# A change to a kernel

A Trainium2 kernel in Tile for eight cores. Each change is traced through the code before it is run; then its result is given, and at the end why.

## The inputs

From the reference program:

~~~python
D_MODEL = 1024
BATCH = 1
SEQ = 2048
DEPTH = 1
N_META = 16
RWKV_WIDTH = D_MODEL // 2
HEAD_DIM = 64
RWKV_HEADS = RWKV_WIDTH // HEAD_DIM
W_LORA = 64
A_LORA = 64
G_LORA = 128
RWKV_PROJ = 3 * RWKV_WIDTH + W_LORA + A_LORA + G_LORA
RWKV_SPLITS = [RWKV_WIDTH, 2 * RWKV_WIDTH, 3 * RWKV_WIDTH, 3 * RWKV_WIDTH + W_LORA, 3 * RWKV_WIDTH + W_LORA + A_LORA]
GN_EPS = 64e-5
S5_WIDTH = D_MODEL // 2
S5_GROUP = 16
S5_GROUPS = S5_WIDTH // S5_GROUP
S5_STATE = 64
N_BRANCH = 2
PROJ_WIDTH = RWKV_PROJ + S5_WIDTH + N_BRANCH * D_MODEL
D_FF = 2816
CONV_W = 3
RMS_EPS = 1e-6
kernel_name = "rwkv7_s5_gated_hybrid_block"
~~~

The reference program's inputs, by name, type and shape, before any split over the cores:

~~~text
x: bfloat16 [1, 2048, 1024]
meta_tokens: bfloat16 [16, 1024]
norm_mix_pre: bfloat16 [1, 1024]
norm_mix_post: bfloat16 [1, 1024]
w_in: bfloat16 [1, 1024, 4352]
rwkv_shift_mu: bfloat16 [1, 1792]
rwkv_w0: bfloat16 [1, 512]
rwkv_w_up: bfloat16 [1, 64, 512]
rwkv_a0: bfloat16 [1, 512]
rwkv_a_up: bfloat16 [1, 64, 512]
rwkv_g_up: bfloat16 [1, 128, 512]
rwkv_k_k: bfloat16 [1, 512]
rwkv_k_a: bfloat16 [1, 512]
rwkv_r_k: bfloat16 [1, 8, 64]
rwkv_ln_gain: bfloat16 [1, 512]
rwkv_ln_bias: bfloat16 [1, 512]
rwkv_w_branch: bfloat16 [1, 512, 1024]
s5_lambda_re: bfloat16 [1, 32, 64]
s5_lambda_im: bfloat16 [1, 32, 64]
s5_log_dt: bfloat16 [1, 32]
s5_b_re: bfloat16 [1, 32, 64, 16]
s5_b_im: bfloat16 [1, 32, 64, 16]
s5_c_re: bfloat16 [1, 32, 16, 64]
s5_c_im: bfloat16 [1, 32, 16, 64]
s5_d: bfloat16 [1, 512]
s5_w_glu: bfloat16 [1, 512, 2048]
w_out: bfloat16 [1, 1024, 1024]
norm_ffn_pre: bfloat16 [1, 1024]
norm_ffn_post: bfloat16 [1, 1024]
ffn_w_up: bfloat16 [1, 1024, 5632]
ffn_conv_w: bfloat16 [1, 3, 2816]
ffn_conv_b: bfloat16 [1, 2816]
ffn_w_down: bfloat16 [1, 2816, 1024]
~~~

## The kernel

This version passes the check below. Parts that the changes do not touch are left out, as marked.

~~~python
import contextlib
import numpy as np
import ml_dtypes
from concourse import bass, mybir
from concourse.kernels.custom_comms.mesh import tile_mesh_allgather_device, tile_mesh_alltoall_device
F32 = mybir.dt.float32
BF = mybir.dt.bfloat16
ACT = mybir.ActivationFunctionType
OP = mybir.AluOpType
KAPPA = float(np.exp(-0.5) / 2)
NJ = 34
NC5 = 258
GROUPS = [list(range(8))]
DBG = None
def input_shard_spec():
    a = ("core_a", "core_b", "hbm")
    return {
        "s5_lambda_re": (None, a, None),
        "s5_lambda_im": (None, a, None),
        "s5_log_dt": (None, a),
        "s5_b_re": (None, a, None, None),
        "s5_b_im": (None, a, None, None),
        "s5_c_re": (None, a, None, None),
        "s5_c_im": (None, a, None, None),
        "s5_d": (None, a),
    }
def const_tables():
    p = np.arange(128)[:, None]
    f = np.arange(128)[None, :]
    dec = np.exp(-KAPPA * (f - p))
    cols = {}
    cols["ident"] = np.eye(128)
    cols["blk"] = ((p // 64) == (f // 64)) * 1.0
    cols["mba"] = np.where(p < f, np.exp(-KAPPA * (f - p - 1)), 0)
    cols["mbr"] = np.where(p <= f, dec, 0)
    cols["mka"] = cols["mba"]
    cols["mkr"] = cols["mbr"]
    cols["mn"] = cols["mba"].T
    for l in range(1, 7):
        cols["l%d" % l] = (((p >> l) == (f >> l)) & (((p >> (l - 1)) & 1) == 1) & (((f >> (l - 1)) & 1) == 0)) * 1.0
    cols["l1u"] = cols["l1"].T
    cols["drow"] = np.broadcast_to(np.exp(-KAPPA * (f + 1)), (128, 128))
    perm = np.zeros((128, 128))
    perm[(np.arange(128) + 64) % 128, np.arange(128)] = 1
    cols["perm"] = perm
    names = list(cols)
    tab = np.concatenate([cols[n] for n in names], 1).astype(ml_dtypes.bfloat16)
    t = np.arange(128)
    re = (t < 64)
    small = {
        "akt": np.exp(-KAPPA * t),
        "bkl": np.exp(-KAPPA * (127 - t)),
        "off0": np.where(re, 0.25, 0.0), "off1": np.where(re, 0.5, 0.25),
        "off2": np.where(re, 0.25, 0.5), "off3": np.where(re, 0.5, 0.75),
        "sgn": np.where(re, 1.0, -1.0),
    }
    sn = list(small)
    pw = np.zeros((4, 9))
    pw[0, :8] = pw[1, :8] = np.arange(7, -1, -1)
    pw[2] = pw[3] = np.arange(9)
    stab = np.concatenate([np.stack([small[n] for n in sn], 1), np.broadcast_to(pw.reshape(1, 36), (128, 36)),
                           np.broadcast_to(np.arange(259)[None, :], (128, 259))], 1).astype(np.float32)
    pc = np.zeros((8, 128, 2), np.float32)
    pc[0, :, 0] = 1.0
    pc[1:, :, 1] = 1.0
    return names, tab, sn, stab, pc
def kernel(tc, ins, outs):
    nc = tc.nc
    V, S, G, T = nc.vector, nc.scalar, nc.gpsimd, nc.tensor
    names, tab_np, sn, stab_np, pc_np = const_tables()
    tab_d = nc.inline_tensor(tab_np, name="ctab")
    stab_d = nc.inline_tensor(stab_np, name="stab")
    pc_d = nc.inline_tensor(pc_np, name="pctab")
    pid = nc.sync.partition_id()
    pidv = nc.vector.partition_id()
    es = contextlib.ExitStack()
    with es:
        cp = es.enter_context(tc.sbuf_pool(name="const", bufs=1))
        wp = es.enter_context(tc.sbuf_pool(name="w", bufs=1))
        ap_ = es.enter_context(tc.sbuf_pool(name="act", bufs=1))
        tp = es.enter_context(tc.sbuf_pool(name="tmp", bufs=2))
        e_s5t = contextlib.ExitStack()
        s5t = e_s5t.enter_context(tc.sbuf_pool(name="s5t", bufs=1))
        e_n1 = contextlib.ExitStack()
        n1 = e_n1.enter_context(tc.sbuf_pool(name="n1", bufs=1))
        e_s5 = contextlib.ExitStack()
        s5p = e_s5.enter_context(tc.sbuf_pool(name="s5m", bufs=1, side="right"))
        e_rp = contextlib.ExitStack()
        rp = e_rp.enter_context(tc.sbuf_pool(name="rwkv", bufs=1, side="right"))
        e_pr = contextlib.ExitStack()
        pp = es.enter_context(tc.psum_pool(name="ps", bufs=5))
        dp = es.enter_context(tc.tile_pool(name="dram", bufs=1, space=bass.MemoryType.DRAM))
        es.enter_context(nc.allow_low_precision(reason="bf16"))
        def ps(dt=F32, n=512):
            return pp.tile([128, n], dt, name="ps", tag="ps", bufs=5)
        def pf(dt=F32, n=512):
            return pp.tile([128, n], dt, name="pf", tag="pf", bufs=2)
        def pg_(dt=F32, n=512):
            return pp.tile([128, n], dt, name="pg", tag="pg", bufs=1)
        def dbg(name, ap):
            if DBG is not None:
                DBG(nc, name, ap)
        x = ins["x"][0]
        xm = [n1.tile([128, 1024], BF, name="xm%d" % i) for i in range(2)]
        xb = n1.tile([17, 2, 1024], BF, name="xb")
        xh = n1.tile([17, 1024], BF, name="xh")
        idb = cp.tile([128, 128], BF, name="idb")
        tb = cp.tile([128, tab_np.shape[1]], BF, name="tb")
        st = cp.tile([128, stab_np.shape[1]], F32, name="st")
        V.memset(xb[0:1, 0, :], 0.0)
        nc.scalar.dma_start(out=xb[1:17, 0, :], in_=ins["meta_tokens"][:, :])
        nc.sync.dma_start(out=xm[0][:], in_=x[bass.ds(pid * 256, 128), :])
        nc.sync.dma_start(out=xm[1][:], in_=x[bass.ds(pid * 256 + 128, 128), :])
        nc.sync.dma_start(out=xb[:, 1, :], in_=x[bass.ds(((pid + 7) % 8) * 256 + 239, 17), :])
        nc.scalar.dma_start(out=idb[:], in_=tab_d[:, 0:128])
        nc.sync.dma_start(out=st[:, 0:len(sn) + 36], in_=stab_d[:, 0:len(sn) + 36])
        C = {n: tb[:, 128 * i:128 * i + 128] for i, n in enumerate(names)}
        SC = {n: st[:, i:i + 1] for i, n in enumerate(sn)}
        o_ = len(sn)
        PW = st[:, o_:o_ + 36]
        jrow = st[:, o_ + 36:o_ + 295]
        i_mba = names.index("mba")
        mask512 = tb[:, 128 * i_mba:128 * i_mba + 512]
        ident = idb[:]
        w8 = {}
        def wload(name, dram_ap, nk, cols, eng=None):
            t = wp.tile([128, 4096], BF, name="w8", tag="w8", bufs=4)
            v = t[:, 0:nk * cols].rearrange("p (k c) -> p k c", k=nk)
            (eng or nc.sync).dma_start(out=v, in_=dram_ap.rearrange("(k p) c -> p k c", p=128))
            w8[name] = v
            return v
        w_in = ins["w_in"][0]
        sx = s5_load_lambda(nc, ins, s5t)
        rows0 = cp.tile([128, 128], BF, name="rows0")
        rows1 = cp.tile([128, 128], BF, name="rows1")
        rows2 = cp.tile([128, 128], BF, name="rows2")
        G.memset(rows0[:], 0.0)
        G.memset(rows2[:], 0.0)
        G.memset(rows1[:], 0.0)
        off = {}
        for rt_, params in ((rows0, [("gpre", "norm_mix_pre", 8, nc.scalar), ("mu", "rwkv_shift_mu", 14, nc.scalar), ("w0", "rwkv_w0", 4, nc.sync), ("a0", "rwkv_a0", 4, nc.sync)]),
                            (rows2, [("kk", "rwkv_k_k", 4, G), ("ka", "rwkv_k_a", 4, G), ("rk", "rwkv_r_k", 4, G), ("lg", "rwkv_ln_gain", 4, G), ("lb", "rwkv_ln_bias", 4, G),
                                     ("gmp", "norm_mix_post", 8, G), ("gfp", "norm_ffn_pre", 8, G)])):
            r0 = 0
            for nm, key, n, eng in params:
                src = ins[key][0]
                if nm == "rk":
                    src = src.rearrange("(t a) k -> t (a k)", t=4)
                else:
                    src = src.rearrange("(t c) -> t c", c=128)
                eng.dma_start(out=rt_[r0:r0 + n, :], in_=src)
                off[nm] = (rt_ is rows2, r0)
                r0 += n
        ones = cp.tile([128, 128], BF, name="ones")
        V.memset(ones[:], 1.0)
        wup = cp.tile([128, 512], BF, name="wup")
        aup = cp.tile([128, 512], BF, name="aup")
        gup = cp.tile([128, 512], BF, name="gup")
        V.memset(wup[64:128, :], 0.0)
        V.memset(aup[0:64, :], 0.0)
        nc.sync.dma_start(out=wup[0:64, :], in_=ins["rwkv_w_up"][0])
        nc.sync.dma_start(out=aup[64:128, :], in_=ins["rwkv_a_up"][0])
        wload("lora", w_in[:, 1536:1792], 8, 256)
        nc.sync.dma_start(out=jrow, in_=stab_d[:, o_ + 36:o_ + 295])
        wload("k", w_in[:, 512:1024], 8, 512)
        wload("r", w_in[:, 0:512], 8, 512)
        nc.sync.dma_start(out=tb[:], in_=tab_d[:, :])
        wload("v", w_in[:, 1024:1536], 8, 512)
        wload("u", w_in[:, 1792:2304], 8, 512)
        wload("g0", w_in[:, 2304:2816], 8, 512)
        nc.sync.dma_start(out=gup[:], in_=ins["rwkv_g_up"][0])
        nc.sync.dma_start(out=rows1[0:66, :], in_=ins["ffn_conv_w"][0].rearrange("w (t c) -> (w t) c", c=128))
        nc.sync.dma_start(out=rows1[66:88, :], in_=ins["ffn_conv_b"][0].rearrange("(t c) -> t c", c=128))
        PD = cp.tile([128, 40], F32, name="PD")
        V.memset(PD[:, 30:31], 1e-6)
# ... lines 176 to 178 left out
        hnT = ap_.tile([128, 8, 273], BF, name="hnT")
        hT = ap_.tile([128, 8, 258], BF, name="hT")
        ss = n1.tile([128, 3], F32, name="ss")
        V.memset(ss[:], 1.0)
        wrm = n1.tile([128, 1], F32, name="wrm")
        S.activation(wrm[:], PD[:, 30:31], ACT.Sqrt)
        hns = [n1.tile([128, 1024], BF, name="hn%d" % i) for i in range(3)]
# ... lines 186 to 201 left out
        P0 = cp.tile([128, 128], F32, name="P0")
# ... lines 203 to 205 left out
        def par(nm, i):
            return pars(nm, i, 1)
        def pars(nm, i, n):
            b, o = off[nm]
            return P0[:, 64 * b + o + i:64 * b + o + i + n]
        for i, k1 in ((0, 8), (2, 8), (1, 4)):
            xt, n, c0 = tiles[i]
# ... lines 213 to 220 left out
        def proj(w, m, c0=0, c1=273, ps=ps):
            pt = ps()
            for k in range(8):
                T.matmul(pt[:, 0:c1 - c0], w[:, k, 128 * m:128 * m + 128], hnT[:, k, c0:c1], start=k == 0, stop=k == 7)
            return pt
        def shift(pt, mi, out, n=272):
            q = tp.tile([128, 272], F32, name="q")
            S.activation(q[:, 0:n], pt[:, 1:1 + n], ACT.Copy, scale=PD[:, mi:mi + 1])
            V.scalar_tensor_tensor(out, pt[:, 0:n], par("mu", mi), q[:, 0:n], OP.mult, OP.add)
        zb1 = s5t.tile([128, 2], F32, name="zb1")
# ... lines 231 to 233 left out
        wa = rp.tile([128, 272], BF, name="wa")
        gd = rp.tile([128, 272], BF, name="gd")
# ... lines 236 to 245 left out
        SEG = [(0, 128, 0), (128, 128, 129), (256, 16, 258)]
        thw = pr.tile([128, 4, 275], F32, name="thw", tag="fA")
        G.memset(thw[:], 0.0)
        rst = pr.tile([128, 4, 275], F32, name="rst", tag="fB")
        G.memset(rst[:], 1.0)
        for (_, _, q0) in SEG:
            G.memset(rst[:, :, q0:q0 + 1], 0.0)
        tha = pr.tile([128, 4, 272], BF, name="tha")
# ... lines 254 to 262 left out
        cw = pr.tile([128, 4, 275], F32, name="cw")
        V.tensor_tensor_scan(cw.rearrange("p m t -> p (m t)"), rst.rearrange("p m t -> p (m t)"), thw.rearrange("p m t -> p (m t)"), 0.0, OP.mult, OP.add)
        Ew = pr.tile([128, 4, 275], F32, name="Ew", tag="fB")
        Ei = pr.tile([128, 4, 275], F32, name="Ei", tag="fA")
# ... lines 267 to 273 left out
        blk2 = cp.tile([128, 2], BF, name="blk2")
        V.tensor_copy(blk2[:], C["blk"].rearrange("p (h x) -> p h x", x=64)[:, :, 0])
        zer = cp.tile([128, 128], BF, name="zer")
        V.memset(zer[:], 0.0)
        blk2k = cp.tile([128, 4, 2], BF, name="blk2k")
        kk2 = cp.tile([128, 4], F32, name="kk2")
        V.tensor_tensor(kk2[:], pars("kk", 0, 4), pars("kk", 0, 4), OP.mult)
        V.tensor_tensor(blk2k[:], blk2.unsqueeze(1).to_broadcast([128, 4, 2]), kk2.unsqueeze(2).to_broadcast([128, 4, 2]), OP.mult)
        kr_ = pr.tile([128, 4, 272], BF, name="kr_")
        vv = rp.tile([128, 4, 272], BF, name="vv")
        rr = pr.tile([128, 4, 272], BF, name="rr")
        for m in range(4):
            shift(proj(w8["k"], m), 4 + m, kr_[:, m, :])
        kkn = pr.tile([128, 4, 272], BF, name="kkn")
        kst = ps()
        for m in range(4):
            sq = pr.tile([128, 272], BF, name="kksq", bufs=4)
# ... lines 291 to 293 left out
        nr = pr.tile([128, 24], F32, name="nr")
# ... lines 295 to 298 left out
        nrb = pr.tile([128, 24], BF, name="nrb")
# ... lines 300 to 309 left out
        kp = pr.tile([128, 4, 272], BF, name="kp")
        bb = pr.tile([128, 4, 272], BF, name="bb")
# ... lines 312 to 321 left out
        AR, BK, RT, BKH = [], [], [], []
        dec = rp.tile([128, 2, 4], F32, name="dec")
        for ci, (t0, L, q0) in enumerate(SEG):
            ar = rp.tile([128, 4, 2, L], BF, name="ar%d" % ci)
            bk = rp.tile([128, 4, 2, L], BF, name="bk%d" % ci)
            V.scalar_tensor_tensor(ar[:, :, 0, :], kkn[:, :, t0:t0 + L], -1.0, Ew[:, :, q0:q0 + L], OP.mult, OP.mult)
            V.tensor_tensor(bk[:, :, 0, :], bb[:, :, t0:t0 + L], Ei[:, :, q0 + 1:q0 + 1 + L], OP.mult)
            V.tensor_tensor(ar[:, :, 1, :], rr[:, :, t0:t0 + L], Ew[:, :, q0 + 1:q0 + 1 + L], OP.mult)
            (V if ci == 0 else G).tensor_tensor(bk[:, :, 1, :], kp[:, :, t0:t0 + L], Ei[:, :, q0 + 1:q0 + 1 + L], OP.mult)
            AR.append(ar)
            BK.append(bk)
            rt = rp.tile([128, 4, L], BF, name="rt%d" % ci)
            G.tensor_tensor(rt[:], ar[:, :, 1, :], C["drow"][:, 0:L].unsqueeze(1).to_broadcast([128, 4, L]), OP.mult)
            RT.append(rt)
            if ci < 2:
                V.tensor_copy(dec[:, ci, :], Ew[:, :, q0 + 128])
                bh = rp.tile([128, 4, 2, 128], BF, name="bh%d" % ci)
# ... lines 339 to 343 left out
        for i, (xt, n, c0) in enumerate(tiles):
# ... lines 345 to 348 left out
            if i == 2:
                S.copy(hT[:, :, 0:2], pv_[:, :, 15:17])
            else:
                S.copy(hT[:, :, c0 - 15:c0 - 15 + n], pv_[:, :, 0:n])
        us = s5p.tile([128, 4, 8, NJ], BF, name="us", tag="s1")
# ... lines 354 to 356 left out
        u_d = dp.tile([512, 272], BF, name="u_d")
        nc.sync.dma_start(out=u_d.rearrange("(m p) x -> p m x", p=128), in_=us.rearrange("p m s j -> p m (s j)"))
        U5 = s5p.tile([128, 32, NJ], BF, name="U5", tag="s2")
        for s_ in range(8):
            nc.sync.dma_start(out=U5[16 * s_:16 * s_ + 16], in_=u_d.rearrange("(g h) (s j) -> s h g j", h=16, s=8)[s_])
        wload("g1", w_in[:, 2816:3328], 8, 512)
        wload("g2", w_in[:, 3328:3840], 8, 512)
        UA = s5p.tile([128, 8, 4, NJ], BF, name="UA", tag="s3")
        tile_mesh_alltoall_device(tc, UA.rearrange("p r g j -> p r (g j)"), U5.rearrange("p (r g) j -> p r (g j)", g=4), replica_groups=GROUPS)
        Cmat = cp.tile([128, 128], BF, name="Cmat")
        V.scalar_tensor_tensor(Cmat[:], C["blk"], -1.0 / 64, ident, OP.mult, OP.add)
        bon = rp.tile([128, 4, 258], BF, name="bon")
        rks = []
        for m in range(4):
            rk = tp.tile([128, 258], BF, name="rkp", tag="b1", bufs=4)
            V.scalar_tensor_tensor(rk[:], rr[:, m, 14:272], par("rk", m), kp[:, m, 14:272], OP.mult, OP.mult)
            rks.append(rk)
        gates = ap_.tile([128, 16, 258], BF, name="gates")
        def gate_unit(j):
            pt = proj(w8["g%d" % (j // 4)], j % 4, 15, 273, pg_)
            S.activation(gates[:, j, :], pt[:, 0:258], ACT.Sigmoid)
        def side():
            yield
            yield
            for m in range(4):
# ... lines 382 to 384 left out
                yield
            yield from par5
            for _ in range(12):
                yield
# ... lines 389 to 391 left out
        def fill():
            for j in range(12):
                gate_unit(j)
                if j == 3:
                    wload("g3", w_in[:, 3840:4352], 8, 512)
            wload("glu1", ins["s5_w_glu"][0][:, 1024:2048], 4, 1024)
            wload("glu0", ins["s5_w_glu"][0][:, 0:1024], 4, 1024)
            for j in range(12, 16):
                gate_unit(j)
# ... lines 401 to 404 left out
        RPT = rp.tile([128, 4, 272], BF, name="RPT")
        YL = rp.tile([128, 4, 272], F32, name="YL")
        EX = rp.tile([128, 4, 128], BF, name="EX")
        gg = rp.tile([128, 4, 258], BF, name="gg")
        PHI = [None, rp.tile([128, 4, 128], BF, name="phi1"), rp.tile([128, 4, 128], BF, name="phi2")]
        PSI = [None, rp.tile([128, 4, 128], BF, name="psi1"), rp.tile([128, 4, 128], BF, name="psi2")]
        def solve(ci, L, heads, tt, tn, res):
            H = len(heads)
            W = H * L
            Nb = ch.tile([128, H, L], BF, name="Nb" + tn)
            for e in sorted({e for e, _ in heads}):
                hs = [(i, p) for i, (ee, p) in enumerate(heads) if ee == e]
                sl = slice(64 * e, 64 * e + 64)
                if L == 128:
                    for i, p in hs:
# ... lines 420 to 422 left out
                        V.tensor_tensor(tt[:, i, :], pt[:, :], mask512, OP.mult)
                else:
                    pt = ps()
                    for i, p in hs:
# ... lines 427 to 444 left out
            def mk(nm):
                return C[nm][0:L, 0:L].unsqueeze(1).to_broadcast([L, H, L])
            idm = mk("ident")
            Q = ch.tile([128, H, L], BF, name="Q" + tn, bufs=2)
            Tm = ch.tile([128, H, L], BF, name="T" + tn, bufs=2)
            V.tensor_tensor(Q[0:L], tt[0:L, :, 0:L], mk("l1u"), OP.mult)
            V.tensor_tensor(Q[0:L], Q[0:L], idm, OP.add)
            if L == 128:
# ... lines 453 to 455 left out
                S.copy(Tm[:], pn[:, 0:512].rearrange("p (a t) -> p a t", a=4))
            else:
                G.tensor_tensor(Tm[0:L], Nb[0:L], mk("l1"), OP.mult)
                G.tensor_tensor(Tm[0:L], Tm[0:L], idm, OP.add)
            M = ch.tile([128, H, L], BF, name="M" + tn)
            V.tensor_tensor(M[0:L], Nb[0:L], mk("l2"), OP.mult)
            yield
            nlev = 6 if L == 128 else 4
            for l in range(2, nlev + 1):
                pw_ = ps()
                for i in range(H):
                    T.matmul(pw_[0:L, L * i:L * i + L], M[0:L, i, :], Q[0:L, i, :], start=True, stop=True)
                if l < nlev:
                    M = ch.tile([128, H, L], BF, name="M" + tn)
                    (V if l == 2 else G).tensor_tensor(M[0:L], Nb[0:L], mk("l%d" % (l + 1)), OP.mult)
                W1 = ch.tile([128, H, L], BF, name="W1" + tn)
                S.copy(W1[0:L], pw_[0:L, 0:W].rearrange("p (a t) -> p a t", a=H))
# ... lines 473 to 476 left out
                Qn = ch.tile([128, H, L], BF, name="Q" + tn, bufs=2)
                V.tensor_tensor(Qn[0:L], pq[0:L, 0:W].rearrange("p (a t) -> p a t", a=H), Q[0:L], OP.add)
                Q = Qn
                if l < nlev:
# ... lines 481 to 484 left out
                    Tn = ch.tile([128, H, L], BF, name="T" + tn, bufs=2)
                    S.copy(Tn[0:L], ptm[0:L, 0:W].rearrange("p (a t) -> p a t", a=H))
                    Tm = Tn
                elif L == 128:
# ... lines 489 to 491 left out
                    Tn = ch.tile([128, H, L], BF, name="T" + tn, bufs=2)
# ... lines 493 to 495 left out
            if L == 128:
# ... lines 497 to 499 left out
                W1 = ch.tile([128, H, L], BF, name="W1" + tn)
# ... lines 501 to 507 left out
        def pre(ci):
# ... lines 509 to 513 left out
            A2 = ch.tile([128, 2, 4, 128], BF, name="A2", bufs=2)
            Vt = ch.tile([128, 4, 128], BF, name="Vt", bufs=2)
            S.activation(A2[0:L, 0].rearrange("p a t -> p (a t)"), pt[0:L, 0:512], ACT.Copy, scale=SC["akt"][0:L])
            S.copy(Vt[0:L], pt[0:L, 512:1024].rearrange("p (a t) -> p a t", a=4))
            BH = dW = None
            if ci < 2:
# ... lines 520 to 523 left out
                BH = ch.tile([128, 4, 2, 128], BF, name="BH", bufs=2)
                S.activation(BH.rearrange("p a b t -> p (a b t)"), pt[:, :], ACT.Copy, scale=SC["bkl"])
                dW = ch.tile([128, 4, 128], BF, name="dW", bufs=1)
                for p in range(4):
                    G.tensor_scalar(dW[:, p, :], ident, dec[:, ci, p:p + 1], float(np.exp(-KAPPA * 128)), OP.mult, OP.mult)
            return A2, Vt, BH, dW
        def tail(ci, opnd, tts, qf):
            t0, L, q0 = SEG[ci]
            W = 4 * L
# ... lines 533 to 538 left out
            U = ch.tile([128, 2, 4, 128], BF, name="U", bufs=2)
            for b in range(2):
# ... lines 541 to 546 left out
                if b == 0:
                    S.copy(o, i_)
                else:
                    V.tensor_copy(o, i_)
            yield
            if ci < 2:
# ... lines 553 to 556 left out
                GT = ch.tile([128, 4, 128], BF, name="GT")
# ... lines 558 to 567 left out
                if ci == 1:
# ... lines 569 to 574 left out
                    for e in range(2):
                        sl = slice(64 * e, 64 * e + 64)
                        (V.tensor_copy if e else S.copy)(EX[sl, :, 0:64], pf_[sl].rearrange("p (a t) -> p a t", a=4)[:, :, 64 * e:64 * e + 64])
                    tile_mesh_allgather_device(tc, EXA, EX.rearrange("p a b -> p (a b)"), "R p f -> S p R f", replica_groups=GROUPS, stream="rk")
                pf_ = ps()
                for p in range(4):
                    o = pf_[:, 128 * p:128 * p + 128]
                    if ci == 0:
                        T.matmul(o, BH[:, p, 0, :], U[:, 0, p, :], start=True, stop=False)
                        T.matmul(o, ident, dW[:, p, :], start=False, stop=True)
                    else:
                        T.matmul(o, GT[:, p, :], PHI[1][:, p, :], start=True, stop=True)
                if ci == 0:
                    V.tensor_tensor(PHI[1][:], pf_.rearrange("p (a t) -> p a t", a=4), blkb, OP.mult)
                else:
                    S.copy(PHI[2][:], pf_.rearrange("p (a t) -> p a t", a=4))
            yield
# ... lines 592 to 597 left out
            else:
                RH = ch.tile([128, 4, L], BF, name="RH%d" % ci)
# ... lines 600 to 614 left out
        def weave(gens, stagger=1, side=None):
            live = list(gens)
            started = 1
            while live:
                for g in live[:started]:
                    if next(g, StopIteration) is StopIteration:
                        live.remove(g)
                        started -= 1
                    if side is not None:
                        next(side, None)
                started = min(len(live), max(started, 0) + stagger)
        EXt = wp.tile([128, 4096], BF, name="EXA", tag="w8", bufs=4)
        EXA = EXt.rearrange("p (r f) -> p r f", r=8)
        tt_, Q_ = {}, {}
        gens = []
        for ci in range(2):
            for e in range(2):
                tt_[ci, e] = ch.tile([128, 4, 512], BF, name="tt%d_%d" % (ci, e))
                Q_[ci, e] = []
                gens.append(solve(ci, 128, [(e, p) for p in range(4)], tt_[ci, e], "%d%d" % (ci, e), Q_[ci, e]))
        ttt = ch.tile([128, 8, 64], BF, name="ttt")
# ... lines 636 to 639 left out
        for _ in sd:
            pass
        def acc(ci):
            if ci < 2:
                return (lambda e, p, i: tt_[ci, e][:, p, 128 * i:128 * i + 128]), (lambda e, p: Q_[ci, e][0][:, p, :])
            return (lambda e, p, i: ttt[0:16, 4 * e + p, 16 * i:16 * i + 16]), (lambda e, p: Qt[0][0:16, 4 * e + p, :])
        weave([tail(ci, pre(ci), *acc(ci)) for ci in range(3)])
        dbg("EX", EX)
# ... lines 648 to 654 left out
        y_d = dp.tile([512, 272], BF, name="y_d")
        y5v = y5.rearrange("p r g j -> p (r g) j")
        for t_ in range(8):
            (nc.sync if t_ % 2 else nc.gpsimd).dma_start(out=y_d.rearrange("(g h) (t j) -> t h g j", h=16, t=8)[t_], in_=y5v[16 * t_:16 * t_ + 16])
        yT = ap_.tile([128, 4, 272], BF, name="yT")
        nc.sync.dma_start(out=yT[:], in_=y_d.rearrange("(m p) x -> p m x", p=128))
        dbg("yT", yT)
        P1 = cp.tile([128, 128], F32, name="P1")
# ... lines 663 to 668 left out
        def tokstat(pt, col, a, n, first, last):
            for i, c in enumerate(TOK3):
                T.matmul(pt[:, 3 * col + i:3 * col + i + 1], a[:, c:c + 128], ones[:, 0:1], start=False, stop=last and i == 2)
        TOK3 = (2, 130, 0)
        BACK3 = ((2, 0, 128), (130, 0, 128), (0, 0, 2))
        shh = cp.tile([128, 3], F32, name="shh")
        hst = pf()
        T.matmul(hst[:, 0:3], zer[:], zer[:, 0:3], start=True, stop=False)
        for m in range(8):
            sq = tp.tile([128, 258], BF, name="hsq", tag="b1", bufs=4)
# ... lines 679 to 681 left out
        SALL = po.tile([128, 8, 4, 64], BF, name="SALL")
        V.memset(SALL[:, 0], 0.0)
        SBD = po.tile([128, 4, 128], BF, name="SBD")
# ... lines 685 to 699 left out
        yg = po.tile([128, 4, 258], BF, name="yg")
        gst = ps()
        for m in range(4):
            pt = ps()
            T.matmul(pt[:, 0:258], SBD[:, m, :], RPT[:, m, 14:272], start=True, stop=True)
            y_ = tp.tile([128, 258], BF, name="y_", tag="b1", bufs=4)
# ... lines 706 to 710 left out
            sq = tp.tile([128, 258], BF, name="ysq", tag="b1", bufs=4)
# ... lines 712 to 715 left out
        gr = po.tile([128, 24], F32, name="gr")
        grb = po.tile([128, 24], BF, name="grb")
# ... lines 718 to 720 left out
        for m in range(4):
# ... lines 722 to 725 left out
            yn = tp.tile([128, 258], BF, name="yn", tag="b1", bufs=4)
# ... lines 727 to 730 left out
        for m in range(8):
            pa, pb = pf(), pf()
            for k in range(4):
                T.matmul(pb[:, 0:272], w8["glu1"][:, k, 128 * m:128 * m + 128], yT[:, k, :], start=k == 0, stop=k == 3)
            for k in range(4):
                T.matmul(pa[:, 0:272], w8["glu0"][:, k, 128 * m:128 * m + 128], yT[:, k, :], start=k == 0, stop=k == 3)
            th = tp.tile([128, 272], BF, name="thg")
            S.activation(th[:], pb[:, 0:272], ACT.Sigmoid)
            zg = tp.tile([128, 272], BF, name="zg")
            V.tensor_tensor(zg.rearrange("p (j t) -> p t j", t=8), th.rearrange("p (t j) -> p t j", t=8), pa[:, 0:272].rearrange("p (t j) -> p t j", t=8), OP.mult)
            G.tensor_tensor(gates[:, 8 + m, :], zg[:, 14:272], gates[:, 8 + m, :], OP.mult)
        dbg("mixb", gates)
        wload("wbr", ins["rwkv_w_branch"][0], 4, 1024)
        for m in range(8):
            pt = ps()
            for k in range(4):
                T.matmul(pt[:, 0:258], w8["wbr"][:, k, 128 * m:128 * m + 128], yg[:, k, :], start=k == 0, stop=k == 3)
            V.tensor_tensor(gates[:, m, :], pt[:, 0:258], gates[:, m, :], OP.mult)
            V.tensor_tensor(gates[:, m, :], gates[:, m, :], gates[:, 8 + m, :], OP.add)
        mixi = gates
        e_ch.close()
        e_rp.close()
        e_s5.close()
        e_po.close()
        r2 = contextlib.ExitStack()
        lp = r2.enter_context(tc.sbuf_pool(name="late", bufs=1, side="right", reuse_waits="tile"))
        wload("wo0", ins["w_out"][0][:, 0:512], 8, 512)
        wload("wo1", ins["w_out"][0][:, 512:1024], 8, 512)
        mg = lp.tile([128, 8, 258], BF, name="mg")
        mf = lp.tile([128, 8, 258], BF, name="mf")
        hg = lp.tile([128, 8, 258], BF, name="hg")
        for m in range(8):
            G.tensor_scalar(hg[:, m, :], hT[:, m, :], par("gfp", m), None, OP.mult)
        pgf = cp.tile([128, 8], F32, name="pgf")
        V.tensor_tensor(pgf[:], pars("gmp", 0, 8), pars("gfp", 0, 8), OP.mult)
        pst = ps()
        T.matmul(pst[:, 0:9], zer[:], zer[:, 0:9], start=True, stop=False)
        for m in range(8):
            pt = pf()
            for k in range(8):
                T.matmul(pt[:, 0:258], w8["wo%d" % (m // 4)][:, k, 128 * (m % 4):128 * (m % 4) + 128], mixi[:, k, :], start=k == 0, stop=k == 7)
            sq = lp.tile([128, 258], BF, name="sq1", bufs=2)
            S.activation(sq[:], pt[:, 0:258], ACT.Square)
            S.activation(mg[:, m, :], pt[:, 0:258], ACT.Copy, scale=par("gmp", m))
            S.activation(mf[:, m, :], pt[:, 0:258], ACT.Copy, scale=pgf[:, m:m + 1])
            sg = lp.tile([128, 258], BF, name="sg1", bufs=2)
            V.tensor_tensor(sg[:], mg[:, m, :], mg[:, m, :], OP.mult)
            sh = lp.tile([128, 258], BF, name="sh1", bufs=2)
            V.tensor_tensor(sh[:], mg[:, m, :], hT[:, m, :], OP.mult)
            tokstat(pst, 0, sq, 258, False, False)
            tokstat(pst, 1, sg, 258, False, False)
            tokstat(pst, 2, sh, 258, False, m == 7)
        r1 = lp.tile([128, 3], F32, name="r1")
        S.activation(r1[:], pst[:, 0:3], ACT.Sqrt, bias=eps6, scale=1.0 / 1024)
        V.reciprocal(r1[:], r1[:])
        r2_ = lp.tile([128, 3], F32, name="r2")
        V.tensor_tensor(r2_[:], r1[:], pst[:, 3:6], OP.mult)
        V.scalar_tensor_tensor(r2_[:], pst[:, 6:9], 2.0, r2_[:], OP.mult, OP.add)
        V.tensor_tensor(r2_[:], r2_[:], r1[:], OP.mult)
        V.tensor_tensor(r2_[:], r2_[:], shh[:], OP.add)
        V.tensor_scalar(r2_[:], r2_[:], 0.0, None, OP.max)
        S.activation(r2_[:], r2_[:], ACT.Sqrt, bias=eps6, scale=1.0 / 1024)
        V.reciprocal(r2_[:], r2_[:])
        rb = lp.tile([128, 2, 3], BF, name="rb")
        V.tensor_copy(rb[:, 0, :], r2_[:])
        V.tensor_tensor(rb[:, 1, :], r2_[:], r1[:], OP.mult)
        AB = lp.tile([128, 2, 258], BF, name="AB")
        for a in range(2):
            pt = ps()
            for i, (c, t0, n) in enumerate(BACK3):
                T.matmul(pt[:, c:c + n], rb[:, a, i:i + 1].to_broadcast([128, 128]), ident[:, t0:t0 + n], start=True, stop=True)
            (S.copy if a else V.tensor_copy)(AB[:, a, :], pt[:, 0:258])
        hf = lp.tile([128, 8, 258], BF, name="hf")
        for m in range(8):
            t2 = lp.tile([128, 258], BF, name="t2", bufs=2)
            V.tensor_tensor(t2[:], hg[:, m, :], AB[:, 0, :], OP.mult)
            V.tensor_tensor(hf[:, m, :], mf[:, m, :], AB[:, 1, :], OP.mult)
            V.tensor_tensor(hf[:, m, :], hf[:, m, :], t2[:], OP.add)
        dbg("hf", hf)
        wrm2 = lp.tile([128, 1], F32, name="wrm2")
        S.activation(wrm2[:], r2_[:, 0:1], ACT.Gelu_apprx_tanh)
        fup = ins["ffn_w_up"][0]
        act = lp.tile([128, 22, 256], BF, name="ffact")
        def cwv(w, m):
            return P1[:, 22 * w + m:22 * w + m + 1]
        for b in range(6):
            nm = 4 if b < 5 else 2
            wa_ = wload("ua", fup[:, 512 * b:512 * b + 128 * nm], 8, 128 * nm)
            wb_ = wload("ub", fup[:, 2816 + 512 * b:2816 + 512 * b + 128 * nm], 8, 128 * nm)
            for i in range(nm):
                m = 4 * b + i
                pa, pb = ps(), ps()
                for k in range(8):
                    T.matmul(pa[:, 0:258], wa_[:, k, 128 * i:128 * i + 128], hf[:, k, :], start=k == 0, stop=k == 7)
                for k in range(8):
                    T.matmul(pb[:, 0:256], wb_[:, k, 128 * i:128 * i + 128], hf[:, k, 2:258], start=k == 0, stop=k == 7)
                t1 = lp.tile([128, 256], F32, name="t1", bufs=2)
                S.activation(t1[:], pa[:, 2:258], ACT.Identity, scale=cwv(2, m), bias=cwv(3, m))
                V.scalar_tensor_tensor(t1[:], pa[:, 1:257], cwv(1, m), t1[:], OP.mult, OP.add)
                V.scalar_tensor_tensor(t1[:], pa[:, 0:256], cwv(0, m), t1[:], OP.mult, OP.add)
                S.activation(t1[:], t1[:], ACT.Gelu_apprx_tanh)
                V.tensor_tensor(act[:, m, :], pb[:, 0:256], t1[:], OP.mult)
        dbg("act", act)
        hres = lp.tile([128, 2, 1024], BF, name="hres")
        xr = lp.tile([128, 2, 1024], BF, name="xr")
        nc.sync.dma_start(out=xr[:], in_=x[bass.ds(pid * 256, 256), :].rearrange("(t p) f -> p t f", t=2))
        for t_ in range(2):
            pt = pf(BF, 1024)
            for k in range(8):
                T.transpose(pt[:, 128 * k:128 * k + 128], mg[:, k, 2 + 128 * t_:130 + 128 * t_], ident)
            V.scalar_tensor_tensor(hres[:, t_, :], pt[:, :], r1[:, t_:t_ + 1], xr[:, t_, :], OP.mult, OP.add)
        gfo = lp.tile([128, 1024], BF, name="gfo")
        nc.sync.dma_start(out=gfo[:], in_=ins["norm_ffn_post"][0:1, :].to_broadcast([128, 1024]))
        wd = []
        for b in range(6):
            nk = 4 if b < 5 else 2
            t = lp.tile([128, nk, 1024], BF, name="wd%d" % b)
            nc.sync.dma_start(out=t[:], in_=ins["ffn_w_down"][0][512 * b:512 * b + 128 * nk, :].rearrange("(k p) c -> p k c", p=128))
            wd.append(t)
        OG = lp.tile([128, 2, 8, 1024], BF, name="OG")
        out = outs[0][0]
        for t_ in range(2):
            pts = [ps(), ps()]
            for h in range(2):
                for k in range(22):
                    T.matmul(pts[h][:, :], act[:, k, 128 * t_:128 * t_ + 128], wd[k // 4][:, k % 4, 512 * h:512 * h + 512], start=k == 0, stop=k == 21)
            ss = tp.tile([128, 2], F32, name="ss2")
            for h in range(2):
                sq = lp.tile([128, 512], F32, name="sq", bufs=2)
                S.activation(sq[:, 0:512], pts[h][:, :], ACT.Square, accum_out=ss[:, h:h + 1])
            V.tensor_tensor(ss[:, 0:1], ss[:, 0:1], ss[:, 1:2], OP.add)
            S.activation(ss[:, 0:1], ss[:, 0:1], ACT.Sqrt, bias=eps6, scale=1.0 / 1024)
            V.reciprocal(ss[:, 0:1], ss[:, 0:1])
            fo = lp.tile([128, 1024], BF, name="fo", bufs=2)
            for h in range(2):
                sl = slice(512 * h, 512 * h + 512)
                tm = lp.tile([128, 512], F32, name="tm", bufs=2)
                V.scalar_tensor_tensor(tm[:], pts[h][:, :], ss[:, 0:1], gfo[:, sl], OP.mult, OP.mult)
                V.tensor_tensor(fo[:, sl], tm[:], hres[:, t_, sl], OP.add)
            tile_mesh_allgather_device(tc, OG[:, t_], fo[:], "R p f -> S p R f", replica_groups=GROUPS, stream="out%d" % t_)
            for hh in range(2):
                eng = nc.sync if hh == 0 else nc.scalar
                eng.dma_start(out=out.rearrange("(r t p) f -> t p r f", t=2, p=128)[t_][:, 4 * hh:4 * hh + 4], in_=OG[:, t_, 4 * hh:4 * hh + 4])
        r2.close()
def s5_load_lambda(nc, ins, cp):
    R = 4
    q = nc.sync
    lr = cp.tile([R, 2, 64], BF, name="lr")
    li = cp.tile([R, 2, 64], BF, name="li")
    ld = cp.tile([128, R], BF, name="ld")
    q.dma_start(out=lr[:], in_=ins["s5_lambda_re"][0].unsqueeze(1).to_broadcast([R, 2, 64]))
    q.dma_start(out=li[:], in_=ins["s5_lambda_im"][0].unsqueeze(1).to_broadcast([R, 2, 64]))
    q.dma_start(out=ld[:], in_=ins["s5_log_dt"][0:1, :].to_broadcast([128, R]))
    cls = []
    for key in ("s5_c_re", "s5_c_im"):
        cl = cp.tile([64, 2, 64], BF, name="cl" + key)
        q.dma_start(out=cl[:], in_=ins[key][0].rearrange("g h n -> (g h) n").unsqueeze(1).to_broadcast([64, 2, 64]))
        cls.append(cl)
    p = nc.gpsimd
    Br = cp.tile([128, 4, 16], BF, name="Br5")
    Bi = cp.tile([128, 4, 16], BF, name="Bi5")
    for d in range(2):
        p.dma_start(out=Br[64 * d:64 * d + 64], in_=ins["s5_b_re"][0].rearrange("g n h -> n g h"))
        p.dma_start(out=Bi[64 * d:64 * d + 64], in_=ins["s5_b_im"][0].rearrange("g n h -> n g h"))
    drow = cp.tile([R, 8, 16], BF, name="drow")
    p.dma_start(out=drow[:], in_=ins["s5_d"][0].rearrange("(g h) -> g h", h=16).unsqueeze(1).to_broadcast([R, 8, 16]))
    return dict(lr=lr, li=li, ld=ld, drow=drow, Br=Br, Bi=Bi, cls=cls)
def s5_angles(nc, sx, sp, cp, ps, SC, PW, ident, zero):
    V, S, G, T = nc.vector, nc.scalar, nc.gpsimd, nc.tensor
    INV = 0.15915494309189535
    R = 4
    def t4(name):
        return cp.tile([128, R], F32, name=name)
    pt = ps(BF, 1024)
    T.transpose(pt[:, 0:R], sx["lr"].rearrange("p a b -> p (a b)"), ident[0:R, 0:R])
    T.transpose(pt[:, R:2 * R], sx["li"].rearrange("p a b -> p (a b)"), ident[0:R, 0:R])
    rec, fli, dt, xx, yt, ex, tx = t4("rec"), t4("fli"), t4("dt"), t4("xx"), t4("yt"), t4("ex"), t4("tx")
    S.activation(dt[:], sx["ld"][:], ACT.Exp, bias=zero)
    V.tensor_scalar(rec[:], pt[:, 0:R], -1e-4, None, OP.min)
    V.tensor_copy(fli[:], pt[:, R:2 * R])
    V.tensor_tensor(xx[:], rec[:], dt[:], OP.mult)
    V.scalar_tensor_tensor(yt[:], fli[:], INV, dt[:], OP.mult, OP.mult)
    n8 = t4("n8")
    s5_wrap(nc, yt[:], yt[:], n8[:])
    S.activation(ex[:], xx[:], ACT.Exp)
    S.activation(tx[:], xx[:], ACT.Tanh, scale=0.5)
    r8 = sp.tile([128, 4], F32, name="r8")
    S.activation(r8[:], xx[:], ACT.Exp, scale=8.0)
    mg = cp.tile([128, 4, 4, 9], F32, name="mg5")
    pwv = PW.rearrange("p (a b) -> p a b", a=4).unsqueeze(2).to_broadcast([128, 4, 4, 9])
    V.tensor_tensor(mg[:], pwv, xx.unsqueeze(1).unsqueeze(3).to_broadcast([128, 4, 4, 9]), OP.mult)
    S.activation(mg[:], mg[:], ACT.Exp)
    SS = cp.tile([128, 156], F32, name="SS5")
    rn = cp.tile([128, 156], F32, name="rn5")
    arg = SS[:, 0:144].rearrange("p (a g j) -> p a g j", a=4, g=4)
    V.tensor_tensor(arg, pwv, yt.unsqueeze(1).unsqueeze(3).to_broadcast([128, 4, 4, 9]), OP.mult)
    for a in range(4):
        V.tensor_scalar(arg[:, a], arg[:, a], SC["off%d" % a], None, OP.add)
    V.tensor_copy(SS[:, 144:148], yt[:])
    V.tensor_scalar(SS[:, 148:152], yt[:], 0.25, None, OP.add)
    V.tensor_scalar(SS[:, 152:156], yt[:], 0.5, None, OP.mult)
    s5_wrap(nc, SS[:], SS[:], rn[:])
    S.activation(SS[:], SS[:], ACT.Sin, scale=6.283185)
    y8 = t4("y8")
    V.tensor_scalar(y8[:], yt[:], 8.0, None, OP.mult)
    s5_wrap(nc, y8[:], y8[:], n8[:])
    V.tensor_scalar(y8[:], y8[:], SC["sgn"], None, OP.mult)
    sx.update(r8=r8, y8=y8, arg=arg, sins=[SS[:, 144 + 4 * i:148 + 4 * i] for i in range(3)], mg=mg, ex=ex, tx=tx, rec=rec, fli=fli)
def s5_wrap(nc, dst, src, n):
    MAG = 12582912.0
    nc.vector.tensor_scalar(n, src, MAG, MAG, OP.add, OP.subtract)
    nc.vector.tensor_tensor(dst, src, n, OP.subtract)
def s5_phases(nc, sx, sp, jrow, zero):
    V, S = nc.vector, nc.scalar
    NI = 259
    NB = 8 * NI
    SA = sp.tile([128, NB], F32, name="SA5")
    rnd = [sp.tile([128, NB // 2], F32, name="rna5", tag="fa"), sp.tile([128, NB // 2], F32, name="rnb5", tag="fb")]
    h = [SA[:, 0:NB // 2], SA[:, NB // 2:NB]]
    si, co = [q.rearrange("p (g j) -> p g j", g=4) for q in h]
    V.tensor_tensor(si, sx["y8"].unsqueeze(2).to_broadcast([128, 4, NI]), jrow.unsqueeze(1).to_broadcast([128, 4, NI]), OP.mult)
    V.tensor_scalar(h[1], h[0], 0.25, None, OP.add)
    for q, r in zip(h, rnd):
        s5_wrap(nc, q, q, r[:])
    S.activation(SA[:], SA[:], ACT.Sin, scale=6.283185, bias=zero)
    sx.update(si=si, co=co)
def s5_tables(nc, sx, cp):
    V, S = nc.vector, nc.scalar
    arg, mg, ex, tx, rec, fli = [sx[k] for k in ("arg", "mg", "ex", "tx", "rec", "fli")]
    sn_, cs_, sh_ = sx["sins"]
    def t4(name):
        return cp.tile([128, 4], F32, name=name)
    V.tensor_tensor(arg, arg, mg[:], OP.mult)
    em, pr, qi, den, cr, ci, tmp = t4("em"), t4("pr5"), t4("qi5"), t4("den"), t4("cr5"), t4("ci5"), t4("tmp5")
    V.scalar_tensor_tensor(em[:], ex[:], 1.0, tx[:], OP.add, OP.mult)
    V.tensor_tensor(pr[:], em[:], cs_, OP.mult)
    V.tensor_tensor(tmp[:], sh_, sh_, OP.mult)
    V.scalar_tensor_tensor(pr[:], tmp[:], -2.0, pr[:], OP.mult, OP.add)
    V.tensor_tensor(qi[:], ex[:], sn_, OP.mult)
    V.tensor_tensor(den[:], rec[:], rec[:], OP.mult)
    V.tensor_tensor(tmp[:], fli[:], fli[:], OP.mult)
    V.tensor_tensor(den[:], den[:], tmp[:], OP.add)
    V.reciprocal(den[:], den[:])
    V.tensor_tensor(cr[:], pr[:], rec[:], OP.mult)
    V.tensor_tensor(tmp[:], qi[:], fli[:], OP.mult)
    V.tensor_tensor(cr[:], cr[:], tmp[:], OP.add)
    V.tensor_tensor(cr[:], cr[:], den[:], OP.mult)
    V.tensor_tensor(ci[:], qi[:], rec[:], OP.mult)
    V.tensor_tensor(tmp[:], pr[:], fli[:], OP.mult)
    V.tensor_tensor(ci[:], ci[:], tmp[:], OP.subtract)
    V.tensor_tensor(ci[:], ci[:], den[:], OP.mult)
    sx.update(cr=cr, ci=ci)
def s5_params(nc, tc, sx, sp, cp, ps, C, ident):
    V, S, G, T = nc.vector, nc.scalar, nc.gpsimd, nc.tensor
    R = 4
    c4r, c4i, arg, Br, Bi, cls, drow = [sx[k] for k in ("cr", "ci", "arg", "Br", "Bi", "cls", "drow")]
    cBr = cp.tile([128, 4, 16], F32, name="cBr")
    cBi = cp.tile([128, 4, 16], F32, name="cBi")
    tb5 = cp.tile([128, 4, 16], F32, name="tb5")
# ... lines 990 to 997 left out
    EE = cp.tile([128, 4, 15, 16], BF, name="EE5")
    G.memset(EE[:], 0.0)
    Fq = cp.tile([128, 4, 9, 16], BF, name="Fq5")
    CT = []
    for key, cl in zip("ri", cls):
        pt = ps(BF, 1024)
        T.transpose(pt[:, 0:64], cl.rearrange("p a b -> p (a b)"), ident[0:64, 0:64])
        ct = cp.tile([128, 4, 16], F32, name="ct" + key)
        S.copy(ct.rearrange("p a b -> p (a b)"), pt[:, 0:64])
        CT.append(ct)
    for h in range(2):
        gs = slice(2 * h, 2 * h + 2)
        def bc(a, b, n):
            return arg[:, a, gs, 0:n].unsqueeze(3).to_broadcast([128, 2, n, 16]), b[:, gs].unsqueeze(2).to_broadcast([128, 2, n, 16])
        e1 = cp.tile([128, 2, 9, 16], F32, name="e15")
        e2 = cp.tile([128, 2, 9, 16], F32, name="e25")
# ... lines 1014 to 1016 left out
        e1 = cp.tile([128, 2, 9, 16], F32, name="e15")
        e2 = cp.tile([128, 2, 9, 16], F32, name="e25")
# ... lines 1019 to 1021 left out
    dvf = cp.tile([128, 4], F32, name="dvf5")
# ... lines 1023 to 1025 left out
    SF = sp.tile([128, 3, 4, 128], BF, name="SF5")
    dg = cp.tile([128, 4, 128], BF, name="dg5")
# ... lines 1028 to 1043 left out
def s5_main(nc, tc, sp, tp, ps, C, UA, sx, dbg):
    V, S, G, T = nc.vector, nc.scalar, nc.gpsimd, nc.tensor
    SF, r8, co, si = sx["SF"], sx["r8"], sx["co"], sx["si"]
    N = NC5
    Xr = sp.tile([128, 4, N], BF, name="Xr", tag="s1")
    zin = sp.tile([128, 4, N + 1], F32, name="zin", tag="fa")
    zz = sp.tile([128, 4, N + 1], F32, name="zz", tag="fb")
    zb = sp.tile([128, 4, N], BF, name="zb", tag="s2")
    Xs = sp.tile([128, 4, N], BF, name="Xs", tag="s1")
    V.memset(zz[:, :, 0:1], 0.0)
    for g in range(4):
# ... lines 1055 to 1061 left out
        w = tp.tile([128, N], F32, name="w5", tag="thg")
# ... lines 1063 to 1067 left out
    for g in range(4):
        p2 = ps()
        T.matmul(p2[:, 0:N], C["perm"], zb[:, g, :], start=True, stop=True)
        w = tp.tile([128, N], F32, name="w5", tag="thg")
# ... lines 1072 to 1075 left out
    SB = sp.tile([128, 8, 4, NJ], BF, name="SB", tag="s2")
# ... lines 1077 to 1085 left out
    y5 = sp.tile([128, 8, 4, NJ], BF, name="y5", tag="s3")
    tile_mesh_alltoall_device(tc, y5.rearrange("p r g j -> p r (g j)"), SB.rearrange("p r g j -> p r (g j)"), replica_groups=GROUPS)
    sx["y5"] = y5
~~~

## The check

Each version is built for the chip and then run in the instruction-level simulator with its race detector on. The run must end, and the outputs must be finite and agree with the reference within bounds. A version can fail by a data race, a semaphore race, a deadlock, NaN or inf, wrong values, a read of memory that it has not written, or a refusal by the build. The simulator fills memory that was never written with NaN and refuses most reads of bytes that still belong to an earlier tile. Tile gives a tile its slot at its first write; tiles of one tag take their slots in the order in which the code first writes them, while other ready work may be reordered; a deadlock over slots is found when the kernel is built. The race detector takes semaphore waits and drains, with what follows from them, as order. Queue order serves between TensorE's matmuls and transposes, except in the row-tile case below; on another engine it does not order a compute instruction's write after an earlier compute instruction's read, whatever the distance. It also counts as data races, when nothing orders them, two engines on one PSUM bank and 32-partition quadrant, reads included; two matmuls from different row tiles of one tiling mode into one bank and quadrant; and two Pool instructions in which different Q7 cores both read or both write the same 16 partitions, the cores being counted from each operand's start partition. A wait on an engine's compute instruction covers its earlier compute instructions. Most reads of SBUF or PSUM bytes last written under another tensor's name are refused, padding included.

## Change 1, to the kernel above

~~~diff
--- before.py
+++ after.py
@@ -2,6 +2,7 @@
 import numpy as np
 import ml_dtypes
 from concourse import bass, mybir
+from concourse.libnrt import PhysicalAddress, get_dma_mask_from_physical, logical_to_physical_core_id
 from concourse.kernels.custom_comms.mesh import tile_mesh_allgather_device, tile_mesh_alltoall_device
 F32 = mybir.dt.float32
 BF = mybir.dt.bfloat16
@@ -24,6 +25,25 @@
         "s5_c_im": (None, a, None, None),
         "s5_d": (None, a),
     }
+def chip_core(arm, rank):
+    phys = logical_to_physical_core_id(arm.logical - arm.logical % 8 + rank, arm.node_id_4)
+    pa = PhysicalAddress.from_phys(phys, node_id=arm.node_id_4)
+    return pa, get_dma_mask_from_physical(arm.pa.phys, phys)
+def gather_to_first(tc, every, mine, stream):
+    with tc.collective(replica_groups=GROUPS, shared_outs=[every], sems=1, stream=stream) as cc:
+        (sem,) = cc.sems
+        for arm in tc.SwitchCoreId([mybir.EngineType.Pool], n=256):
+            me = arm.logical % 8
+            if me:
+                pa, mask = chip_core(arm, 0)
+                cc.remote_dma(every[:, me], mine, remote_sem=sem, pid=pa.pnc, routing_id=pa.rid, dma_engine_mask=mask)
+            else:
+                cc.wait_entry_barrier(synchronizes=[every])
+                inc = 0
+                for r in range(1, 8):
+                    pa, _ = chip_core(arm, r)
+                    inc += get_dma_mask_from_physical(pa.phys, arm.pa.phys).bit_count()
+                cc.wait_inc(sem, inc, acquire=[every])
 def const_tables():
     p = np.arange(128)[:, None]
     f = np.arange(128)[None, :]
@@ -848,6 +868,7 @@
             nc.sync.dma_start(out=t[:], in_=ins["ffn_w_down"][0][512 * b:512 * b + 128 * nk, :].rearrange("(k p) c -> p k c", p=128))
             wd.append(t)
         OG = lp.tile([128, 2, 8, 1024], BF, name="OG")
+        G.memset(OG[:], 0.0)
         out = outs[0][0]
         for t_ in range(2):
             pts = [ps(), ps()]
@@ -867,10 +888,11 @@
                 tm = lp.tile([128, 512], F32, name="tm", bufs=2)
                 V.scalar_tensor_tensor(tm[:], pts[h][:, :], ss[:, 0:1], gfo[:, sl], OP.mult, OP.mult)
                 V.tensor_tensor(fo[:, sl], tm[:], hres[:, t_, sl], OP.add)
-            tile_mesh_allgather_device(tc, OG[:, t_], fo[:], "R p f -> S p R f", replica_groups=GROUPS, stream="out%d" % t_)
-            for hh in range(2):
-                eng = nc.sync if hh == 0 else nc.scalar
-                eng.dma_start(out=out.rearrange("(r t p) f -> t p r f", t=2, p=128)[t_][:, 4 * hh:4 * hh + 4], in_=OG[:, t_, 4 * hh:4 * hh + 4])
+            gather_to_first(tc, OG[:, t_], fo[:], "out%d" % t_)
+            ov = out.rearrange("(r t p) f -> t p r f", t=2, p=128)[t_]
+            nc.scalar.dma_start(out=ov[:, 0], in_=fo[:])
+            nc.sync.dma_start(out=ov[:, 1:4], in_=OG[:, t_, 1:4])
+            nc.scalar.dma_start(out=ov[:, 4:8], in_=OG[:, t_, 4:8])
         r2.close()
 def s5_load_lambda(nc, ins, cp):
     R = 4
~~~

### Trace

1. The diff, hunk by hunk.
   - Imports: three names for physical core addresses and DMA masks.
   - New `chip_core` and `gather_to_first`: one collective with one semaphore, a Pool switch over core ids, a remote DMA on ranks 1..7, and a barrier plus count wait on rank 0.
   - `G.memset(OG[:], 0.0)` after the allocation of `OG` (`[128, 2, 8, 1024]` BF, pool `lp`).
   - End of the `t_` loop: the allgather into `OG[:, t_]` and two output DMAs are replaced by `gather_to_first` and three output DMAs. Their sources are `fo`, `OG[:, t_, 1:4]` and `OG[:, t_, 4:8]`.

2. Space and operands of the memset. `OG` has 2 × 8 × 1024 × 2 = 32768 bytes per partition, and it was allocated before the change, so nothing grows. Pool writes SBUF, which is legal for it. The source `fo` is `[128, 1024]` BF. The destination `every[:, me]` is `OG[:, t_, me]`, also `[128, 1024]` BF, so the shapes agree.

3. Output views. `ov` has shape `[128, 8, 1024]`, that is p, r, f, for one `t_`. The three stores cover r = 0, r = 1..3 and r = 4..7, which is 1 + 3 + 4 = 8 blocks with no overlap. For `t_ = 0`, r = 0 names rows 0..127 of `out`. For `t_ = 1` it names rows 128..255. Across both trips all 16 row blocks are written once.

4. Is the semaphore count on rank 0 right? The sender on rank `me` uses `get_dma_mask_from_physical(arm.pa.phys, phys)`, from itself to rank 0. Rank 0 sums `get_dma_mask_from_physical(pa.phys, arm.pa.phys).bit_count()` over r = 1..7, from rank r to itself. Both take source then destination, so each sender's mask is the one counted. For r = 1, 4 and 7 the pairs are (1,0), (4,0) and (7,0), as on the sending side. The wait therefore counts one increment for each masked engine of each sender. The Trainium skill says a DMA's engines finish independently and that only the full count shows all data landed; the sum is that full count. `t_ = 0` and `t_ = 1` use streams `out0` and `out1` and each opens its own collective.

5. Does anything order a remote write into rank 0's `OG` after rank 0's memset? The collective declares `shared_outs=[every]`, the memset is an earlier write of that tile, and rank 0 calls `cc.wait_entry_barrier(synchronizes=[every])`. The sender's arm shows only `cc.remote_dma(...)`, with no barrier call printed. If the remote DMA waits for the destination's ready signal by itself, the order exists. If it does not, a sender could write while rank 0 is still before its memset. The memset stands ahead of the 44 down-projection matmuls of 512 columns for the first tile, so it is early in practice, but elapsed time is not an order. The printed lines do not decide this; it stays a possible race.

6. Reads on rank 0. `cc.wait_inc(sem, inc, acquire=[every])` ties `OG[:, t_]` to the arrival of all seven blocks, and the two stores from `OG` are traced after it. Block 0 of `OG` is never read; rank 0's block comes from its own `fo`. On rank 0, r = 0 is its rows and r = 1..7 are the peers' rows. The result there is complete and right for both tiles.

7. Reuse of `fo`. It has `bufs=2` and is written in two trips, so trip 0 and trip 1 use separate slots. The remote DMA and `nc.scalar.dma_start(out=ov[:, 0], in_=fo[:])` only read it, after both halves of `fo` are written by VectorE. No slot is taken back inside the loop, so this place is sound.

8. Reads on ranks 1..7. These cores run the same three stores, since the stores stand outside the core switch. Nobody sends to them: every sender names `chip_core(arm, 0)`. Is the read of their `OG` a read of unwritten memory? The memset writes all 32768 bytes of each partition under the name `OG`, so the bytes are defined and the values are zero. There is neither NaN nor a refused read.

9. What ranks 1..7 then store. Take rank 3, `t_ = 0`. Its tokens are rows 768..895 of the full output, as its loads at `pid * 256` show. It stores its `fo` at `ov[:, 0]`, which is rows 0..127, where rank 0's tokens belong. Rows 768..895 come from `OG[:, 0, 3]`, which holds zeros. Rows for r = 1..7 are all zero. Rank 7, `t_ = 1`, puts rows 1920..2047 of the result at rows 128..255 and zeros elsewhere. On seven cores the whole `out` is finite and wrong.

10. Does anything make those outputs unimportant? Before the change each core gathered all eight blocks and wrote the full `out`. `out = outs[0][0]` has the full 2048 rows on each core, and no printed output spec limits the comparison to the first core. The check speaks of the outputs agreeing with the reference. If only the first core's output is compared, step 6 shows it is right; if every core's is, step 9 fails in every element block.

11. Weighing. Steps 2, 3, 4 and 7 close. Step 5 leaves a race that depends on whether a remote DMA waits for its destination's ready signal. Step 9 is certain on every schedule: zeros and misplaced rows on seven cores, finite because of the memset. The forecast is wrong values, with a pass as the main alternative should the comparison read only the first core, and a data race behind that.

Verdict before the run: it gives wrong values (chance of passing: 42 in 100).

### Result

The version passed the check.

## Why change 1 passed

A near version read memory that it had not written, or went out of bounds:

~~~text
concourse.bass_interp.WorkerFailure: Worker process crashed during simulation: 6 (exit code 1)
Worker 6 raised RuntimeError: Attempt to read data for sbuf tensor OG_3643 (id: 439) accessed memory that's potentially conflicting with
- bh1_678 (line 358, id: 127)
- ar2_683 (line 345, id: 128)
- bk2_684 (line 346, id: 129)
- rt2_689 (line 353, 
~~~

From that version to this one:

~~~diff
--- before.py
+++ after.py
@@ -869,4 +869,5 @@
             wd.append(t)
         OG = lp.tile([128, 2, 8, 1024], BF, name="OG")
+        G.memset(OG[:], 0.0)
         out = outs[0][0]
         for t_ in range(2):
~~~

The easiest place to break is the read of `OG` on ranks 1 to 7. `gather_to_first` sends only to `chip_core(arm, 0)`, so nothing fills `OG` there. Yet `nc.sync.dma_start(out=ov[:, 1:4], in_=OG[:, t_, 1:4])` and the store of `OG[:, t_, 4:8]` stand outside the core switch and run on every core. `G.memset(OG[:], 0.0)` is the only writer of those bytes on seven cores.

The near version differs by that line alone. Its worker 6 was refused a read of `OG_3643`, whose bytes still belonged to `bh1`, `ar2`, `bk2` and `rt2`. These are tiles of the closed `rwkv` pool, which was on the right side, as `late` is.

On rank 0, `cc.wait_inc(sem, inc, acquire=[every])` holds the stores until the peers' blocks land. After the join a dependent waits for the largest count over the arms, and the join pads the other arms up to it, so the stores on ranks 1 to 7 do not hang.

The memset is a new write before the remote writes. `shared_outs=[every]` and `cc.wait_entry_barrier(synchronizes=[every])` declare the destination. The detector found no race, so an order exists; likely the senders wait for rank 0's ready signal.

Ranks 1 to 7 store zeros and misplaced rows. As the version passed, their `out` likely is not compared.

The trace in hindsight. Step 11 went wrong. Step 10 rightly left open which cores' outputs are compared, since "no printed output spec limits the comparison to the first core"; step 11 then called step 9 "certain on every schedule". The wrong rows are certain, but that they are compared was assumed. The printed check does not say which cores' outputs are compared. The code gave a hint: `gather_to_first` with `if me:` sends the seven peers' blocks to rank 0 on purpose, and rank 0's three stores are complete.

Step 5 stopped at the sender's arm and left a race open; the pass shows none, though the printed lines do not show the mechanism.

Step 4 counted only rank 0. It did not ask what the stores on ranks 1 to 7 wait for after the join; the padding settles it. Step 8 was right and matches the near version's message. The row numbers of step 9 recount correctly.

To carry over. When an allgather becomes a gather to one core, check that the other cores' unconditional reads of the gather buffer have a local writer, and settle which cores' outputs count before calling their contents a fault.
